# A change to a kernel

A Trainium2 kernel in raw Bass. Each change is traced through the code before it is run; then its result is given, and at the end why.

## The inputs

From the reference program:

~~~python
D_MODEL = 1024
BATCH = 1
SEQ = 1024
DEPTH = 1
DEC_BATCH = 8
DEC_SEQ = 1
PAST_LEN = 2048
PAGE_SIZE = 128
HEAD_DIM = 64
N_HEADS_SB = 8
SB_WIDTH = N_HEADS_SB * HEAD_DIM
SB_BLOCK = 128
SB_BIAS_INIT = -6.0
DIL_CONFIGS = ((128, 1), (512, 4), (2048, 16))
N_DIL_GROUPS = len(DIL_CONFIGS)
HEADS_PER_GROUP = 4
DIL_GROUP_WIDTH = HEADS_PER_GROUP * HEAD_DIM
DIL_WIDTH = N_DIL_GROUPS * DIL_GROUP_WIDTH
IN_SPLITS = (SB_WIDTH,) * 3 + (DIL_WIDTH,) * 3 + (D_MODEL,) * 2
IN_WIDTH = sum(IN_SPLITS)
ROPE_THETA = 10000.0
RMS_EPS = 1e-6
N_EXPERTS = 64
N_EXPERT_GROUPS = 8
TOPK_GROUPS = 4
TOP_K = 8
D_EXPERT = 256
D_SHARED = 256
ROUTED_SCALE = 2.5
MOE_BLOCK_PROMPT = 128
MOE_BLOCK_SAMPLE = 8
kernel_name = 'hybrid_stickbreak_dilated_moe_step'
F32 = jnp.float32
_drawn_inputs = setup_inputs
def setup_inputs(seed: int = 0) -> dict:
    key = jax.random.key(seed)
    ks = iter(jax.random.split(key, 32))
    def nrm(shape, scale=1.0):
        return jax.random.normal(next(ks), shape, jnp.float32) * scale
    def gain(shape):
        return 1.0 + nrm(shape, 0.02)
    n_pages = PAST_LEN // PAGE_SIZE
    n_used = DEC_BATCH * n_pages
    n_pool = n_used + max(1, n_used // 4)
    inp = {}
    inp['x_prompt'] = nrm((BATCH, SEQ, D_MODEL))
    inp['x_sample'] = nrm((DEC_BATCH, DEC_SEQ, D_MODEL))
    inp['cache_sb_kv'] = nrm((DEPTH, n_pool, PAGE_SIZE, 2, N_HEADS_SB, HEAD_DIM))
    inp['page_table'] = jax.random.permutation(next(ks), n_pool)[:n_used].reshape(DEC_BATCH, n_pages).astype(jnp.int32)
    for g, (win, _) in enumerate(DIL_CONFIGS):
        inp['cache_win%d_kv' % g] = nrm((DEPTH, DEC_BATCH, min(win, PAST_LEN), 2, HEADS_PER_GROUP, HEAD_DIM))
    inp['norm1_g'] = gain((DEPTH, D_MODEL))
    inp['w_in'] = nrm((DEPTH, D_MODEL, IN_WIDTH), D_MODEL ** -0.5)
    inp['qn_g'] = gain((DEPTH, HEAD_DIM))
    inp['kn_g'] = gain((DEPTH, HEAD_DIM))
    inp['sb_bias'] = SB_BIAS_INIT + nrm((DEPTH, N_HEADS_SB), 0.1)
    inp['w_br_a'] = nrm((DEPTH, SB_WIDTH, D_MODEL), SB_WIDTH ** -0.5)
    inp['w_br_b'] = nrm((DEPTH, DIL_GROUP_WIDTH, D_MODEL), DIL_GROUP_WIDTH ** -0.5)
    inp['w_out'] = nrm((DEPTH, D_MODEL, D_MODEL), D_MODEL ** -0.5)
    inp['norm2_g'] = gain((DEPTH, D_MODEL))
    inp['w_router'] = nrm((DEPTH, D_MODEL, N_EXPERTS), D_MODEL ** -0.5)
    inp['router_bias'] = nrm((DEPTH, N_EXPERTS), 0.01)
    inp['w_e_gate'] = nrm((DEPTH, N_EXPERTS, D_MODEL, D_EXPERT), D_MODEL ** -0.5)
    inp['w_e_up'] = nrm((DEPTH, N_EXPERTS, D_MODEL, D_EXPERT), D_MODEL ** -0.5)
    inp['w_e_down'] = nrm((DEPTH, N_EXPERTS, D_EXPERT, D_MODEL), D_EXPERT ** -0.5)
    inp['w_s_gate'] = nrm((DEPTH, D_MODEL, D_SHARED), D_MODEL ** -0.5)
    inp['w_s_up'] = nrm((DEPTH, D_MODEL, D_SHARED), D_MODEL ** -0.5)
    inp['w_s_down'] = nrm((DEPTH, D_SHARED, D_MODEL), D_SHARED ** -0.5)
    return inp
def setup_inputs(seed=0):
    import zlib
    import numpy as np
    out = dict(_drawn_inputs(seed))
    spreads = {}
    factors = {'qn_g': 3.554, 'kn_g': 3.178}
    for name, (base, spread) in spreads.items():
        noise = np.random.default_rng([zlib.crc32(name.encode()), seed]).standard_normal(out[name].shape)
        drawn = base * np.exp(spread * noise) if base else spread * noise
        out[name] = __import__('jax').numpy.asarray(drawn.astype(out[name].dtype))
    for name, factor in factors.items():
        out[name] = (out[name] * factor).astype(out[name].dtype)
    return out
~~~

## The kernel

This version passes the check below. Parts that the changes do not touch are left out, as marked.

~~~python
import math
from contextlib import ExitStack
import numpy as np
import concourse.bass as bass
from concourse import mybir
ALU = mybir.AluOpType
ACT = mybir.ActivationFunctionType
F32 = mybir.dt.float32
F32R = mybir.dt.float32r
I32 = mybir.dt.int32
AX_X = mybir.AxisListType.X
P = 128
D = 1024
S = 1024
# ... lines 15 to 29 left out
KC = D // P
# ... lines 31 to 35 left out
DE = 256
BLK = 160
QT = 4
# ... lines 39 to 55 left out
def build(nc, a, o):
# ... lines 57 to 74 left out
    with ExitStack() as ctx:
# ... lines 76 to 81 left out
        ident = sb("ident", [P, P])
        expert_row = sb("expert_row", [1, NBLK + 1], I32)
        slot_info = sb("slot_info", [P, NBLK, 4], I32)
        with ExitStack() as attention:
            turned = attention.enter_context(nc.sbuf_tensor("turned", [P, 20, S], F32))
            phase_project(nc, a, o, scratch, ident, turned)
            branches = ctx.enter_context(ExitStack())
            odT = branches.enter_context(nc.sbuf_tensor("odT", [P, GW // P, T], F32))
            phase_windows(nc, a, o, scratch, ident, turned, odT)
            oT = branches.enter_context(nc.sbuf_tensor("oT", [P, SBH // 2, T], F32))
            phase_stick(nc, a, o, scratch, ident, turned, oT)
# ... lines 93 to 96 left out
            phase_out_route(nc, a, o, scratch, ident, turned, expert_row, slot_info)
        phase_experts(nc, a, o, scratch, ident, expert_row, slot_info)
        phase_finish(nc, a, o, scratch)
def phase_project(nc, a, o, sc, ident, turned):
# ... lines 101 to 118 left out
    with ExitStack() as ctx:
# ... lines 120 to 169 left out
        hT_psum = sem("hT_psum")
# ... lines 171 to 192 left out
        def wait_low(eng, u):
# ... lines 194 to 196 left out
            elif c < POOL_LOW:
# ... lines 198 to 231 left out
        with nc.Block() as block:
            @block.sync
            def _(sp):
# ... lines 235 to 250 left out
                sp.dma_start(ident[:, :], a["ident"]).then_inc(ident_in, 16)
# ... lines 252 to 290 left out
            def _(pool):
# ... lines 292 to 297 left out
                for i in range(NI):
# ... lines 299 to 309 left out
                    pool.tensor_tensor(sqr[:m, :], s_, s_, ALU.mult).then_inc(sqr_ready, 1)
            @block.scalar
            def _(act):
# ... lines 313 to 332 left out
                def take_hT(t):
                    m = rows_of(t)
                    act.wait_ge(hT_psum, t + 1)
# ... lines 336 to 394 left out
            def _(dve):
# ... lines 396 to 400 left out
                def scale_x(t):
# ... lines 402 to 405 left out
                    if t >= 2:
                        dve.wait_ge(hT_psum, t - 1)
                    dve.scalar_tensor_tensor(h[:m, t % 2, :], xin[:m, t % 2, :], r, gain[:m, :], ALU.mult, ALU.mult).then_inc(h_ready, 1)
# ... lines 409 to 413 left out
                def norm(i):
# ... lines 415 to 422 left out
                    chain(dve.tensor_tensor(xh, xh, hrs[:m, :].unsqueeze(2).broadcast_to([m, 8, HD]), ALU.mult))
# ... lines 424 to 427 left out
                    chain(dve.tensor_tensor(xg, xg, gg, ALU.mult))
# ... lines 429 to 433 left out
                    dve.tensor_tensor(ropeA[:m, :].rearrange("p (h d) -> p h d", d=32), x.rearrange("p (h d) -> p h d", d=32), c3, ALU.mult)
                    dve.tensor_tensor(B[:, :, 0, :], x4[:, :, 1, :], s3, ALU.mult)
                    chain(dve.tensor_tensor(B[:, :, 1, :], x4[:, :, 0, :], s3, ALU.mult))
# ... lines 437 to 441 left out
                def score_keys(n):
# ... lines 443 to 448 left out
                    dve.tensor_tensor(prod, kbuf[:, n % NKB], q[:, s % 2, :].unsqueeze(1).broadcast_to([P, GP, SBW]),
                                      ALU.mult).then_inc(s_prod_ready, 1)
# ... lines 451 to 458 left out
                chain(dve.tensor_scalar(qkgain[:, 0, :], qkgain[:, 0, :], HD ** -0.5, None, ALU.mult))
# ... lines 460 to 474 left out
            def _(pe):
                def turn_h(t):
# ... lines 477 to 481 left out
                    for c in range(KC):
                        last = pe.transpose(pH[:, c * P:c * P + m], hv[:, c, :], ident[:m, :m])
                    last.then_inc(hT_psum, 1)
# ... lines 485 to 487 left out
                for i in range(NI + 2):
                    if i < NI:
# ... lines 490 to 495 left out
                        for c in range(KC):
# ... lines 497 to 505 left out
                            elif t == NT - 1:
# ... lines 507 to 510 left out
                    if j >= 0 and items[j]["turned"]:
# ... lines 512 to 517 left out
                        for c in range(4):
                            last = pe.transpose(pT[:, n_turned[j] % 2, c * P:(c + 1) * P],
                                                stage[:, j % NSTAGE, c * P:(c + 1) * P], ident[:, :])
                        last.then_inc(turn_psum, 1)
def phase_stick(nc, a, o, sc, ident, turned, oT):
# ... lines 523 to 526 left out
    for hp in range(SBH // 2):
        for c in range(S // QC):
            top = (c + 1) * QC // P - 1
            for kb in range(top, -1, -1):
                off = max(0, kb * P - c * QC)
                items.append(dict(hp=hp, c=c, kb=kb, off=off, first=kb == top, last=kb == 0, diag=kb * P >= c * QC,
# ... lines 533 to 551 left out
    with ExitStack() as ctx:
# ... lines 553 to 558 left out
        before = sb("before", [P, P])
# ... lines 560 to 621 left out
        with nc.Block() as block:
# ... lines 623 to 639 left out
            def _(dve):
                dve.wait_ge(consts_in, 64)
                dve.tensor_tensor(own_head[:, :], ident[:, 0:HH], ident[:, 32:32 + HH], ALU.add).then_inc(s_mask_ready, 1)
                for b in (2, 3):
                    dve.wait_ge(s_mask_ready, b - 1)
                    dve.tensor_tensor(own_head[:, :], own_head[:, :], ident[:, 32 * b:32 * b + HH], ALU.add).then_inc(s_mask_ready, 1)
                dve.wait_ge(s_mask_ready, 3)
                for i in range(-1, TICKS):
# ... lines 648 to 706 left out
                    if s is not None:
# ... lines 708 to 710 left out
                        dve.tensor_tensor(s_part[:, s % 2, :].rearrange("p (h d) -> p h d", d=HD), s_out.rearrange("p (h d) -> p h d", d=HD),
                                          own_head[:, :].unsqueeze(2).broadcast_to([P, HH, HD]), ALU.mult).then_inc(s_folded, 1)
# ... lines 713 to 715 left out
            def _(pool):
# ... lines 717 to 724 left out
                for i in range(TICKS):
                    if i < NI:
# ... lines 727 to 729 left out
                        if it["diag"]:
                            d = soft[:, i % R, :, off:off + P]
                            pool.tensor_tensor(d, d, before[:, :].unsqueeze(1).broadcast_to([P, 2, P]), ALU.mult).then_inc(soft_masked, 1)
# ... lines 733 to 745 left out
                    if 0 <= j < NI and items[j]["diag"]:
                        pool.wait_ge(prob_ready, j + 1)
                        d = prob[:, j % R, :, items[j]["off"]:items[j]["off"] + P]
                        pool.tensor_tensor(d, d, before[:, :].unsqueeze(1).broadcast_to([P, 2, P]), ALU.mult).then_inc(prob_masked, 1)
# ... lines 750 to 808 left out
            def _(pe):
# ... lines 810 to 812 left out
                for i in range(-1, TICKS):
                    j = i - 3
                    if 0 <= j < NI:
# ... lines 816 to 823 left out
                        if it["first"] and n:
                            pe.wait_ge(out_copied, n)
                        for par in range(2):
                            last = pe.matmul(pO[64 * par:64 * par + 64, off:], v[:, it["kb"], (2 * it["hp"] + par) * HD:(2 * it["hp"] + par + 1) * HD],
                                             prob[:, j % R, par, off:], start=it["first"], stop=it["last"], skip_group_check=True)
# ... lines 829 to 841 left out
                    if 0 <= j < NI:
# ... lines 843 to 849 left out
                        if not it["first"] and prev < QC:
# ... lines 851 to 887 left out
def phase_windows(nc, a, o, sc, ident, turned, odT):
# ... lines 889 to 921 left out
    with ExitStack() as ctx:
# ... lines 923 to 958 left out
        pX = ctx.enter_context(nc.psum_tensor("pX_win", [P, 512], F32))
# ... lines 960 to 1001 left out
        with nc.Block() as block:
# ... lines 1003 to 1048 left out
            def _(pe):
                def sample_values(groups):
                    for g in groups:
                        for h in range(GH):
                            for s in range(NS):
                                dst = pX[:NS, g * GW:(g + 1) * GW] if g < 2 else pO[:NS, (NI - 2) % 2, :GW]
# ... lines 1055 to 1058 left out
                for i in range(-1, STEPS):
# ... lines 1060 to 1071 left out
                    if 0 <= j < NI:
# ... lines 1073 to 1076 left out
                        for h in range(GH):
                            for k in range(nk):
                                last = pe.transpose(pT[:, (h * nk + k) * P:(h * nk + k + 1) * P], e[:, j % ER, h, k * P:(k + 1) * P], ident[:, :])
# ... lines 1080 to 1092 left out
                    if i == ZT - 1:
                        pe.wait_ge(z_ready, NU)
                        pe.transpose(pX[:NR, :P], z[:, :], ident[:, :]).then_inc(zt_psum, 1)
                    if i == ZM:
                        pe.wait_ge(se_ready, 1)
                        pe.transpose(pX[:, :NR], zt[:, :P], ident[:NR, :NR]).then_inc(e_psum, 1)
# ... lines 1099 to 1103 left out
                    for t in tile_at(i, TURN_M):
# ... lines 1105 to 1108 left out
                        for c in range(2):
                            last = pe.transpose(pM[:, c * P:c * P + m], mixed[:m, t % 2, c * P:(c + 1) * P], ident[:m, :m])
# ... lines 1111 to 1143 left out
            def _(dve):
# ... lines 1145 to 1149 left out
                def score(u):
# ... lines 1151 to 1153 left out
                    dve.tensor_tensor(prod[:, u % 2, :], keys[:, s % 2, g * GW:(g + 1) * GW], q[:, s % 2, g * GW:(g + 1) * GW], ALU.mult).then_inc(prod_ready, 1)
# ... lines 1155 to 1158 left out
                for i in range(STEPS):
                    if i < NI:
# ... lines 1161 to 1176 left out
                        dve.tensor_scalar(nmax[:, i % ER, :], packed[:, i % PR, GW:GW + GH], -1.0, None, ALU.mult).then_inc(nmax_ready, 1)
# ... lines 1178 to 1181 left out
                    if i == 0:
                        dve.wait_ge(new_in, 16)
                        chain(dve.tensor_tensor(prodn[:, :], new[:, :DW], new[:, DW:2 * DW], ALU.mult))
# ... lines 1185 to 1187 left out
                    if i == ZT:
                        dve.wait_ge(zt_psum, 1)
                        chain(dve.tensor_copy(zt[:, :P], pX[:NR, :P]))
                        dve.wait_ge(znew_back, 16)
                        chain(dve.tensor_reduce(mde[:, 0:1], zt[:, :], AX_X, ALU.max))
                        dve.tensor_scalar(smax[:, :], mde[:, 0:1], -1.0, None, ALU.mult).then_inc(smax_ready, 1)
# ... lines 1194 to 1196 left out
                    if i == EM:
                        dve.wait_ge(e_psum, 1)
                        dve.wait_ge(em_zero, 1)
                        for s in range(NS):
                            last = dve.tensor_copy(em[:, s, :, s], pX[:, s * 12:(s + 1) * 12])
                        last.then_inc(em_ready, 1)
                    if i == VNEW:
                        dve.wait_ge(mde_back, 16)
                        w3 = mden[:, :, 2:3].broadcast_to([NS, NG * GH, HD])
                        chain(dve.tensor_tensor(vnew[:, :, :].rearrange("p g (h d) -> p (g h) d", d=HD),
                                                new[:, 2 * DW:].rearrange("p (n d) -> p n d", d=HD), w3, ALU.mult))
                    if i == PACK:
                        dve.wait_ge(spv_done, 1)
                        dve.tensor_tensor(s_packed[:, 0:2, :GW], pX[:NS, :].rearrange("p (g n) -> p g n", g=2), vnew[:, 0:2, :], ALU.add)
# ... lines 1211 to 1215 left out
                    for t in tile_at(i, MIX):
# ... lines 1217 to 1219 left out
                        chain(dve.tensor_tensor(wd[:m, :, :], w, comb[:m, t % 2, :, GW + GH:], ALU.mult))
# ... lines 1221 to 1223 left out
                        dve.tensor_tensor(w, w, den[:m, :].unsqueeze(1).broadcast_to([m, NG, GH]), ALU.mult).then_inc(share_ready, 1)
                        if t >= POOL_MIXED:
                            dve.wait_ge(share_ready, t + 1)
                            dve.wait_ge(mixed_ready, t)
                            for g in range(NG):
                                last = dve.tensor_tensor(part[:m, g, :].rearrange("p (h d) -> p h d", d=HD),
                                                         comb[:m, t % 2, g, :GW].rearrange("p (h d) -> p h d", d=HD),
                                                         wg[:m, t % 2, g, :].unsqueeze(2).broadcast_to([m, GH, HD]), ALU.mult)
# ... lines 1232 to 1245 left out
            def _(pool):
# ... lines 1247 to 1256 left out
                def mix(t):
# ... lines 1258 to 1261 left out
                    for g in range(NG):
                        pool.tensor_tensor(part[:m, g, :].rearrange("p (h d) -> p h d", d=HD), comb[:m, t % 2, g, :GW].rearrange("p (h d) -> p h d", d=HD),
                                           wg[:m, t % 2, g, :].unsqueeze(2).broadcast_to([m, GH, HD]), ALU.mult).then_inc(part_step, 1)
# ... lines 1265 to 1283 left out
def phase_gate(nc, a, o, sc, turned, oT, odT):
# ... lines 1285 to 1294 left out
    with ExitStack() as ctx:
# ... lines 1296 to 1322 left out
        with nc.Block() as block:
# ... lines 1324 to 1411 left out
            def _(dve):
# ... lines 1413 to 1425 left out
                for i in range(NI):
# ... lines 1427 to 1435 left out
                    for k in range(2):
                        dve.tensor_tensor(half[:, i % 2, k, :], sig[:, i % 2, k, :], pG[:, i % 2, 2 + k, :NC], ALU.mult).then_inc(half_ready, 1)
# ... lines 1438 to 1443 left out
def phase_out_route(nc, a, o, sc, ident, turned, expert_row, slot_info):
# ... lines 1445 to 1448 left out
    FILL = E * CAP // QT
# ... lines 1450 to 1475 left out
    with ExitStack() as ctx:
# ... lines 1477 to 1496 left out
        before = sb("before_r", [P, P])
        ones = sb("ones_r", [P, P])
        earlier = sb("earlier", [P, EG, EG])
# ... lines 1500 to 1580 left out
        gu_ready = sem("h_gu_ready")
# ... lines 1582 to 1586 left out
        with nc.Block() as block:
            @block.sync
            def _(sp):
# ... lines 1590 to 1601 left out
                sp.dma_start(by_block[:EXTRA, :].rearrange("(n b) x -> b n x", n=QT), fill.unsqueeze(1).broadcast_to([FILL, QT, 2 * BLK])).then_inc(fill_out, 16)
# ... lines 1603 to 1656 left out
            def _(pe):
# ... lines 1658 to 1670 left out
                def turn(u):
# ... lines 1672 to 1675 left out
                    for c in range(KC):
                        last = pe.transpose(pT[:, c * P:c * P + m], h2[:m, u % 2, c * P:(c + 1) * P], ident[:m, :m])
# ... lines 1678 to 1701 left out
                def gate_up(i):
                    n, f = divmod(i, NF)
                    if i == 0:
                        pe.wait_ge(ws_in, 48)
                    if i < 2:
                        pe.wait_ge(x1_ready, NT)
                    else:
                        pe.wait_ge(silu_ready, i - 1)
                    for k in range(2):
                        for c in range(KC):
                            last = pe.matmul(pG[:, i % 2, k, :NC], wgu[:, k, c, f * P:(f + 1) * P], h2T[:, c, n * NC:(n + 1) * NC],
                                             start=(c == 0), stop=(c == KC - 1))
                    last.then_inc(gu_ready, 1)
                for b in range(NT + 3):
# ... lines 1716 to 1723 left out
                    if b >= NT:
                        gate_up(b - NT)
                for i in range(3, NGU - 1):
                    gate_up(i)
                pe.wait_ge(eb_ready, 1)
                pe.matmul(pR[0:1, :NBLK], eb[:NBLK, 1:2], ident[:NBLK, :NBLK], start=True, stop=True).then_inc(eb_psum, 1)
                gate_up(NGU - 1)
                pe.wait_ge(tablef_ready, 1)
                pe.transpose(pT[:, :NBLK], tablef[:, :P], ident[:NBLK, :NBLK])
                pe.transpose(pT[:, P:P + NBLK], tail_rows, ident[:NBLK, :NBLK])
                pe.transpose(pT[:, 2 * P:2 * P + NBLK], slot_weight[:, :P], ident[:NBLK, :NBLK])
                pe.transpose(pT[:, 3 * P:3 * P + NBLK], tail_weight, ident[:NBLK, :NBLK]).then_inc(table_psum, 1)
# ... lines 1736 to 1747 left out
            def _(act):
# ... lines 1749 to 1787 left out
                for i in range(NGU):
                    act.wait_ge(gu_ready, i + 1)
# ... lines 1790 to 1794 left out
            def _(dve):
# ... lines 1796 to 1808 left out
                def choose(t):
# ... lines 1810 to 1820 left out
                    chain(dve.tensor_tensor(eq[:m], eq[:m], earlier[:m], ALU.mult))
                    chain(dve.tensor_tensor(gt[:m], gt[:m], eq[:m], ALU.add))
                    chain(dve.tensor_reduce(rank[:m, :], gt[:m], AX_X, ALU.add))
                    chain(dve.tensor_scalar(gpen[:m, :], rank[:m, :], float(TOPG), -BIG, ALU.is_ge, ALU.mult))
# ... lines 1825 to 1834 left out
                    chain(dve.tensor_tensor(w[:m, t % 2, :], s, mask[:m, t % 2, :], ALU.mult))
                    chain(dve.tensor_reduce(wsum[:m, :], w[:m, t % 2, :], AX_X, ALU.add))
                    chain(dve.reciprocal(wsum[:m, :], wsum[:m, :]))
                    dve.tensor_scalar(w[:m, t % 2, :], w[:m, t % 2, :], wsum[:m, 0:1], 2.5, ALU.mult, ALU.mult).then_inc(weighted, 1)
                    dve.wait_ge(weighted, t + 1)
                def list_pairs(t):
# ... lines 1841 to 1844 left out
                    chain(dve.tensor_tensor(slot[:m, :], slot[:m, :], mask[:m, t % 2, :], ALU.mult))
                    chain(dve.max(d8[:m, :], slot[:m, :]))
                    dve.tensor_scalar(dest[:m, t * TOPK:(t + 1) * TOPK], d8[:m, :], -1.0, None, ALU.add).then_inc(dest_ready, 1)
                    for k in range(TOPK):
                        j = t * TOPK + k
                        last = dve.scalar_tensor_tensor(picked[:m, k, :], slot[:m, :], d8[:m, k:k + 1], w[:m, t % 2, :], ALU.is_equal, ALU.mult,
# ... lines 1851 to 1853 left out
                def count_blocks():
# ... lines 1855 to 1858 left out
                    chain(dve.tensor_tensor_scan(end[:, :], ones[:, :E], nblk[:, :], 0.0, ALU.mult, ALU.add))
                    past, kept, first, row, used = (eb[:, c:c + 1] for c in range(5))
# ... lines 1861 to 1863 left out
                    chain(dve.tensor_tensor(hit[:, :], hit[:, :], end[:, :], ALU.mult))
                    chain(dve.tensor_reduce(first, hit[:, :], AX_X, ALU.max))
                    chain(dve.tensor_scalar(row, past, float(CAP), -float(EXTRA), ALU.mult, ALU.add))
                    chain(dve.tensor_tensor(row, row, number[:, :], ALU.add))
                    chain(dve.tensor_tensor(row, row, first, ALU.subtract))
                    chain(dve.tensor_scalar(used, number[:, :], end[:, E - 1:E], None, ALU.is_lt))
                    chain(dve.tensor_tensor(row, row, used, ALU.mult))
# ... lines 1871 to 1874 left out
                def hidden(i):
                    n, f = divmod(i, NF)
                    dve.wait_ge(silu_ready, i + 1)
                    dve.tensor_tensor(hid[:, f, n * NC:(n + 1) * NC], silu[:, i % 2, :], up[:, i % 2, :], ALU.mult).then_inc(hid_ready, 1)
                chain(dve.memset(one_each, 1.0))
                chain(dve.tensor_tensor_scan(dummy, one_each, one_each, float(T - 1), ALU.mult, ALU.add))
# ... lines 1881 to 1890 left out
                chain(dve.tensor_tensor_scan(base[:, :], ones[:, :E], stride[:, :], float(1 - CAP * BLK), ALU.mult, ALU.add))
# ... lines 1892 to 1894 left out
                for b in range(NT + 4):
# ... lines 1896 to 1901 left out
                    if b < NT:
# ... lines 1903 to 1910 left out
                        dve.scalar_tensor_tensor(h2[:m, b % 2, :].rearrange("p (c q) -> p q c", c=KC), by_chunk(xt), rstd[:m, b:b + 1],
                                                 by_chunk(gain[:m, :]), ALU.mult, ALU.mult).then_inc(h2_ready, 1)
# ... lines 1913 to 1920 left out
                for q in range(QT):
                    dve.tensor_copy(tail_weight[:, q * (BLK - P):(q + 1) * (BLK - P)], slot_weight[:, P:])
                    last = dve.tensor_scalar(tail_rows[:, q * (BLK - P):(q + 1) * (BLK - P)], tablef[:, P:], float(QT), float(q), ALU.mult, ALU.add)
# ... lines 1924 to 1941 left out
def phase_experts(nc, a, o, sc, ident, expert_row, slot_info):
    U = TURN
    NF = DE // P
    TAIL = BLK - P
    QW = D // QT
    JC = KC // QT
    LAG = 2
    FQ = DE // QT
    assert QT * TAIL == P
    h2_quarters = sc["h2"].rearrange("t (q n) -> (t q) n", q=QT)
    x2_quarters = sc["x2"].rearrange("t (q n) -> (t q) n", q=QT)
    w_views = [a[n][0].rearrange("e (p c) f -> e p (c f)", p=P) for n in ("w_e_gate", "w_e_up", "w_e_down")]
    with ExitStack() as ctx:
        sb = lambda name, shape, dt=F32: ctx.enter_context(nc.sbuf_tensor(name, shape, dt))
        sem = sc["semaphore"]
        w = sb("w_e", [P, 2, 3, KC * DE])
        ghi = sb("w_gu_hi", [P, 2, 2, KC, DE], F32R)
        glo = sb("w_gu_lo", [P, 2, 2, KC, DE], F32R)
        whi = sb("w_e_hi", [P, 2, NF * D], F32R)
        wlo = sb("w_e_lo", [P, 2, NF * D], F32R)
        index = sb("index", [P, 2, 2], I32)
        target = sb("target", [P, 2, 4], I32)
        scale = target[:, :, :].bitcast(F32)
        rows = sb("rows", [P, 2, D])
        tail = sb("rows_tail", [P, 2, QW])
        xhi = sb("xT_hi", [P, 2, KC, P], F32R)
        xlo = sb("xT_lo", [P, 2, KC, P], F32R)
        xt = sb("xT_tail", [P, 2, KC, TAIL])
        silu = sb("silu_e", [P, DE])
        hid = sb("hid_e", [P, NF, P])
        silu_q = sb("silu_tail", [P, FQ])
        hid_q = sb("hid_tail_q", [P, FQ])
        hhi = sb("hid_hi", [P, 2, NF, P], F32R)
        hlo = sb("hid_lo", [P, 2, NF, P], F32R)
        hid_t = sb("hid_tail", [P, 2, NF, TAIL])
        y = sb("y_e", [P, D])
        y_tail = sb("y_tail", [P, QW])
        pX = ctx.enter_context(nc.psum_tensor("pX", [P, 2, 512], F32))
        pG = ctx.enter_context(nc.psum_tensor("pG_e", [P, 2, DE], F32))
        pW = ctx.enter_context(nc.psum_tensor("pW_e", [P, 512], F32))
        pH = ctx.enter_context(nc.psum_tensor("pH_e", [P, 512], F32))
        pY = ctx.enter_context(nc.psum_tensor("pY_e", [P, D], F32))
# ... lines 1984 to 1989 stand in the diff
        y_out = sem("e_y_out")
        index_ready = sem("e_index_ready")
        target_ready = sem("e_target_ready")
        x_psum = sem("e_x_psum")
        xhi_ready = sem("e_xhi_ready")
        xlo_ready = sem("e_xlo_ready")
        xt_ready = sem("e_xt_ready")
        ghi_ready = sem("e_ghi_ready")
        glo_ready = sem("e_glo_ready")
        whi_ready = sem("e_whi_ready")
        wlo_ready = sem("e_wlo_ready")
        gu_ready = sem("e_gu_ready")
        gut_ready = sem("e_gut_ready")
        silu_ready = sem("e_silu_ready")
        hid_ready = sem("e_hid_ready")
        hid_q_ready = sem("e_hid_q_ready")
        hT_psum = sem("e_hT_psum")
        hhi_ready = sem("e_hhi_ready")
        silu_q_ready = sem("e_silu_q_ready")
        hlo_ready = sem("e_hlo_ready")
        hid_t_ready = sem("e_hid_t_ready")
        y_ready = sem("e_y_ready")
        y_copied = sem("e_y_copied")
        def seen(it, j, back):
            return not isinstance(it, int) or it * U + j >= back
        with nc.Block() as block:
            def load_last(eng):
                assert T * TOPK > 2 * U * BLK
                return eng.value_load(expert_row[0:1, NBLK:NBLK + 1], min_val=1, max_val=NBLK // U - 2) + 1
            @block.sync
            def _(sp):
                def expert(it, j):
                    return sp.value_load(expert_row[0:1, bass.ds(it * U + j, 1)], min_val=0, max_val=E - 1)
                def load(e, r, k):
                    sp.dma_start(w[:, r, k, :], w_views[k][bass.ds(e, 1)].rearrange("e p n -> (e p) n")).then_inc(w_in[k][r], 16)
                def load_gate_up(it, j):
                    e = expert(it, j)
                    if seen(it, j, 2):
                        sp.wait_ge(gut_ready, it * U + (j - 1))
                        sp.nop(nofuse=True)
                        sp.wait_ge(glo_ready, it * (2 * U) + (2 * j - 2))
                    for k in range(2):
                        load(e, j % 2, k)
                def load_down(it, j):
                    e = expert(it, j)
                    if seen(it, j, 2):
                        sp.wait_ge(y_ready, it * U + (j - 1))
                    load(e, j % 2, 2)
                def body(it):
                    for j in range(U):
                        load_gate_up(it, j)
                        if seen(it, j, 1):
# ... lines 2042 to 2045 left out
                    body(it)
                load_down(last, U - 1)
            @block.gpsimd
            def _(pool):
                def gather(it, j):
                    r = j % 2
                    if seen(it, j, 2):
                        pool.wait_ge(x_psum, it * (3 * U) + 3 * (j - 1))
                    pool.tensor_copy(index[:, r, :], slot_info[:, bass.ds(it * U + j, 1), 0:2]).then_inc(index_ready, 1)
                    pool.wait_ge(index_ready, it * U + (j + 1))
                    pool.nop(nofuse=True)
                    pool.indirect_dma_start(rows[:, r, :], None, sc["h2"], bass.IndirectOffsetOnAxis(ap=index[:, r, 0:1], axis=0)).then_inc(rows_in[r], 16)
                    pool.indirect_dma_start(tail[:, r, :], None, h2_quarters, bass.IndirectOffsetOnAxis(ap=index[:, r, 1:2], axis=0)).then_inc(rows_in[r], 16)
                def aim(it, j):
                    pool.tensor_copy(target[:, j % 2, :], slot_info[:, bass.ds(it * U + j, 1), :]).then_inc(target_ready, 1)
                def scatter(it, j):
                    r = j % 2
                    pool.wait_ge(target_ready, it * U + (j + 1))
                    pool.wait_ge(y_copied, it * (2 * U) + 2 * (j + 1))
                    if seen(it, j, 1):
                        pool.wait_ge(y_out, it * (U * 32) + 32 * j)
                    pool.nop(nofuse=True)
                    pool.indirect_dma_start(sc["x2"], bass.IndirectOffsetOnAxis(ap=target[:, r, 0:1], axis=0), y[:, :], None,
                                            compute_op=ALU.add).then_inc(y_out, 16)
                    pool.indirect_dma_start(x2_quarters, bass.IndirectOffsetOnAxis(ap=target[:, r, 1:2], axis=0), y_tail[:, :], None,
                                            compute_op=ALU.add).then_inc(y_out, 16)
                def body(it, old):
                    for j in range(U):
                        gather(it, j)
                        if old is not None:
                            aim(old, j)
                            scatter(old, j)
                for it in range(LAG):
                    body(it, None)
                last = load_last(pool)
                with pool.Fori(LAG, last + 1) as it:
                    body(it, it - LAG)
                for n in range(LAG):
                    for j in range(U):
                        aim(last - (LAG - 1 - n), j)
                        scatter(last - (LAG - 1 - n), j)
                pool.wait_ge(y_out, last * (U * 32) + U * 32)
# ... lines 2088 to 2113 stand in the diff
                        pe.wait_ge(hid_q_ready, it * U + j)
                    for k in range(2):
                        pe.wait_ge(w_in[k][r], it * (U * 8) + 16 * (j // 2 + 1))
                    for c in range(KC):
                        for q in range(QT):
                            f, h = divmod(q, 2)
                            f0 = c * DE + P * h + f
# ... lines 2121 to 2126 stand in the diff
                        pe.wait_ge(hid_ready, it * U + j)
                    n = 0
                    for c in range(KC):
# ... lines 2130 to 2142 stand in the diff
                    if seen(it, j, 1):
                        pe.wait_ge(hlo_ready, it * U + j)
                        pe.wait_ge(hid_t_ready, it * U + j)
                    for f in range(NF):
                        pe.transpose(hT[:, f, :], hid[:, f, :], ident[:, :])
                    for h in range(2):
                        last = pe.matmul(gT[64 * h:64 * h + 64, :, :], hid_q[:, :], pick[:, h], start=True, stop=True)
                    last.then_inc(hT_psum, 1)
                def down(it, j):
                    r = j % 2
                    pe.wait_ge(hlo_ready, it * U + (j + 1))
                    pe.wait_ge(wlo_ready, it * U + (j + 1))
                    if seen(it, j, 1):
                        pe.wait_ge(y_copied, it * (2 * U) + 2 * j)
                    for h in range(2):
                        n = 0
                        for ht, wt in ((hhi, whi), (hhi, wlo), (hlo, whi)):
                            for f in range(NF):
# ... lines 2161 to 2166 stand in the diff
                            last = pe.matmul(pQ[q * TAIL:(q + 1) * TAIL, :QW], hid_t[:, r, f, :], w[:, r, 2, f * D + q * QW:f * D + (q + 1) * QW],
                                             start=(f == 0), stop=(f == NF - 1))
# ... lines 2169 to 2186 stand in the diff
                    r = j % 2
                    act.wait_ge(w_in[k][r], it * (U * 8) + 16 * (j // 2 + 1))
                    if seen(it, j, 2):
                        act.wait_ge(gu_ready, it * U + (j - 1))
# ... lines 2191 to 2197 stand in the diff
                def w_high(it, j):
                    r = j % 2
                    act.wait_ge(w_in[2][r], it * (U * 8) + 16 * (j // 2 + 1))
                    if seen(it, j, 2):
                        act.wait_ge(y_ready, it * U + (j - 1))
                    act.activation(whi[:, r, :], w[:, r, 2, :], ACT.Copy).then_inc(whi_ready, 1)
                def gate_tail(it, j):
                    act.wait_ge(gut_ready, it * U + (j + 1))
                    if seen(it, j, 1):
                        act.wait_ge(hid_q_ready, it * U + j)
                    act.activation(silu_q[:, :], pW[:, :FQ], ACT.Silu).then_inc(silu_q_ready, 1)
                def gate(it, j):
                    act.wait_ge(gu_ready, it * U + (j + 1))
                    if seen(it, j, 1):
                        act.wait_ge(hid_ready, it * U + j)
                    act.activation(silu[:, :], pG[:, 0, :], ACT.Silu).then_inc(silu_ready, 1)
                def hid_high(it, j):
                    r = j % 2
                    act.wait_ge(hT_psum, it * U + (j + 1))
                    if seen(it, j, 2):
                        act.wait_ge(y_ready, it * U + (j - 1))
                    act.activation(hhi[:, r, :, :], hT, ACT.Copy).then_inc(hhi_ready, 1)
                def put(it, j):
                    act.wait_ge(y_ready, it * U + (j + 1))
                    act.wait_ge(target_ready, it * U + (j + 1))
                    if seen(it, j, 1):
                        act.wait_ge(y_out, it * (U * 32) + 32 * j)
                    act.activation(y[:, :], pY[:, :], ACT.Copy, scale=scale[:, j % 2, 2:3]).then_inc(y_copied, 1)
                    act.activation(y_tail[:, :], pQ[:, :QW], ACT.Copy, scale=scale[:, j % 2, 3:4]).then_inc(y_copied, 1)
                def body(it, which):
                    for j in range(U):
# ... lines 2229 to 2243 stand in the diff
                    rows_high(0, 0, q)
                body(0, "first")
                last = load_last(act)
                with act.Fori(1, last) as it:
                    body(it, "middle")
                body(last, "last")
                put(last, U - 1)
            @block.vector
            def _(dve):
                def gu_low(it, j, k):
                    r = j % 2
                    dve.wait_ge(ghi_ready, it * (2 * U) + (2 * j + k + 1))
                    if seen(it, j, 2):
                        dve.wait_ge(gu_ready, it * U + (j - 1))
                    dve.tensor_tensor(glo[:, r, k, :, :].rearrange("p c f -> p (c f)"), w[:, r, k, :],
                                      ghi[:, r, k, :, :].rearrange("p c f -> p (c f)").bitcast(F32), ALU.subtract).then_inc(glo_ready, 1)
                def rows_low(it, j, q):
                    r = j % 2
                    dve.wait_ge(xhi_ready, it * (2 * U) + (2 * j + q + 1))
                    if seen(it, j, 2):
                        dve.wait_ge(gu_ready, it * U + (j - 1))
                    dve.tensor_tensor(xlo[:, r, 4 * q:4 * q + 4, :], pX[:, q, :].rearrange("p (c t) -> p c t", t=P),
# ... lines 2266 to 2288 stand in the diff
                    r = j % 2
                    dve.wait_ge(hhi_ready, it * U + (j + 1))
                    if seen(it, j, 2):
                        dve.wait_ge(y_ready, it * U + (j - 1))
                    dve.tensor_tensor(hlo[:, r, :, :], hT, hhi[:, r, :, :].bitcast(F32), ALU.subtract).then_inc(hlo_ready, 1)
                    dve.tensor_copy(hid_t[:, r, :, :], gT).then_inc(hid_t_ready, 1)
                def body(it, which):
                    for j in range(U):
# ... lines 2297 to 2314 stand in the diff
                    body(it, "middle")
                body(last, "last")
def phase_finish(nc, a, o, sc):
    sem = sc["semaphore"]
    copied = sem("c_copied")
    with nc.Block() as block:
        @block.sync
        def _(sp):
            sp.dma_start(o[0][0].rearrange("(p n) d -> p (n d)", p=P), sc["x2"][:S, :].rearrange("(p n) d -> p (n d)", p=P)).then_inc(copied, 16)
            sp.dma_start(o[1][:, 0], sc["x2"][S:T, :]).then_inc(copied, 16)
            sp.wait_ge(copied, 32)
_INS = ['x_prompt', 'x_sample', 'cache_sb_kv', 'page_table', 'cache_win0_kv', 'cache_win1_kv', 'cache_win2_kv',
        'norm1_g', 'w_in', 'qn_g', 'kn_g', 'sb_bias', 'w_br_a', 'w_br_b', 'w_out', 'norm2_g', 'w_router', 'router_bias',
        'w_e_gate', 'w_e_up', 'w_e_down', 'w_s_gate', 'w_s_up', 'w_s_down']
_OUTS = ([(1, S, D), (NS, 1, D), (1, 1, S, 2, SBH, HD), (1, NS, 1, 2, SBH, HD)]
         + [s for w in WIN for s in ((1, 1, min(w, S), 2, GH, HD), (1, NS, w, 2, GH, HD))])
def shape_constants():
    c = {}
    i, j = np.arange(P)[:, None], np.arange(P)[None, :]
    c["ident"] = (i == j).astype(np.float32)
    c["ntri"] = -(i >= j).astype(np.float32)
    c["nones"] = -np.ones((P, P), np.float32)
    c["ones"] = np.ones((P, P), np.float32)
    g = np.arange(EG)
    c["earlier"] = np.broadcast_to((g[None, :] < g[:, None]).astype(np.float32), (P, EG, EG)).copy()
    tok = np.arange(NT)[None, :] * P + i
    c["valid"] = (tok < T).astype(np.float32)
    c["tokid"] = tok.astype(np.int32)
    c["turn_first"] = np.broadcast_to(np.arange(0, NBLK, TURN, dtype=np.float32), (P, NBLK // TURN)).copy()
    c["number"] = i.astype(np.float32)
    c["before"] = (i < j).astype(np.float32)
    jj = np.arange(2 * P)[None, :]
    c["band"] = np.where((jj >= i) & (jj <= i + P), 0, -BIG).astype(np.float32)
    share = DIL[2] // (S // P)
    c["pairs"] = np.where((i % share == j % share) & (j <= i), 0, -BIG).astype(np.float32)
    half = HD // 2
    inv = np.float32(10000.0) ** (-np.arange(half, dtype=np.float32) / np.float32(half))
    pos = np.zeros(NT * P, np.float32)
    pos[:S] = np.arange(S)
    pos[S:] = PAST
    ang = pos[:, None] * inv.astype(np.float32)[None, :]
# ... lines 2356 to 2372 left out
~~~

## The check

Each version is built for the chip and then run in the instruction-level simulator with its race detector on. The run must end, and the outputs must be finite and agree with the reference within bounds. A version can fail by a data race, a semaphore race, a deadlock, NaN or inf, wrong values, a read of memory that it has not written, or a refusal by the build. The simulator fills memory that was never written with NaN and refuses most reads of bytes that still belong to an earlier tile.

## Change 1, to the kernel above

~~~diff
--- before.py
+++ after.py
@@ -1984,6 +1984,7 @@
         pQ = ctx.enter_context(nc.psum_tensor("pQ_e", [P, 512], F32))
         hT = pH[:, :NF * P].rearrange("p (f t) -> p f t", f=NF)
         gT = pH[:, NF * P:NF * P + NF * TAIL].rearrange("p (f t) -> p f t", f=NF)
+        xT_turned = pW[:, 2 * FQ:2 * FQ + JC * P].rearrange("p (c n) -> p c n", c=JC)
         pick = ident[:, :].rearrange("p (f h t) -> p h f t", f=NF, h=2)
         w_in = [[sem(f"e_w_in{k}{i}") for i in range(2)] for k in range(3)]
         rows_in = [sem(f"e_rows_in{i}") for i in range(2)]
@@ -2088,26 +2089,26 @@
                 pool.nop(nofuse=True)
             @block.tensor
             def _(pe):
-                def turn_rows(it, j, q):
+                def turn_tail(it, j):
                     r = j % 2
-                    if q == 0:
-                        pe.wait_ge(rows_in[r], it * (U * 16) + 32 * (j // 2 + 1))
-                        if seen(it, j, 1):
-                            pe.wait_ge(xt_ready, it * U + j)
-                    elif q == 1:
-                        if seen(it, j, 1):
-                            pe.wait_ge(xlo_ready, it * (2 * U) + 2 * j)
-                    else:
-                        pe.wait_ge(xlo_ready, it * (2 * U) + (2 * j + 1))
-                    if q < 2:
+                    pe.wait_ge(rows_in[r], it * (U * 16) + 32 * (j // 2 + 1))
+                    if seen(it, j, 1):
+                        pe.wait_ge(xt_ready, it * U + j)
+                    if seen(it, j, 2):
+                        pe.wait_ge(hid_q_ready, it * U + (j - 1))
+                    for c in range(JC):
+                        last = pe.transpose(xT_turned[:, c, :], tail[:, r, c * P:(c + 1) * P], ident[:, :])
+                    last.then_inc(x_psum, 1)
+                def turn_rows(it, j):
+                    r = j % 2
+                    if seen(it, j, 1):
+                        pe.wait_ge(xlo_ready, it * (2 * U) + 2 * j)
+                    for q in range(2):
                         for c in range(4):
                             d0 = (4 * q + c) * P
                             last = pe.transpose(pX[:, q, c * P:(c + 1) * P], rows[:, r, d0:d0 + P], ident[:, :])
-                    else:
-                        for c in range(JC):
-                            last = pe.transpose(pX[:, 0, c * P:(c + 1) * P], tail[:, r, c * P:(c + 1) * P], ident[:, :])
-                    last.then_inc(x_psum, 1)
-                def gate_up(it, j, turn_next):
+                        last.then_inc(x_psum, 1)
+                def gate_up_tail(it, j):
                     r = j % 2
                     pe.wait_ge(xt_ready, it * U + (j + 1))
                     if seen(it, j, 1):
@@ -2121,6 +2122,8 @@
                             last = pe.matmul(pW[q * TAIL:(q + 1) * TAIL, :2 * FQ], xt[:, r, c, :],
                                              w[:, r, 0:2, f0:f0 + P - 1:NF], start=(c == 0), stop=(c == KC - 1))
                     last.then_inc(gut_ready, 1)
+                def gate_up(it, j):
+                    r = j % 2
                     pe.wait_ge(xlo_ready, it * (2 * U) + (2 * j + 2))
                     pe.wait_ge(glo_ready, it * (2 * U) + (2 * j + 2))
                     if seen(it, j, 1):
@@ -2130,13 +2133,7 @@
                         for xs, ws in ((xhi, ghi), (xhi, glo), (xlo, ghi)):
                             last = pe.matmul(pG[:, :, :], xs[:, r, c, :], ws[:, r, :, c, :], start=(n == 0), stop=(n == 3 * KC - 1))
                             n += 1
-                        if c == KC - 1:
-                            last.then_inc(gu_ready, 1)
-                        elif turn_next and c == 1:
-                            turn_rows(it, j + 1, 0)
-                            turn_rows(it, j + 1, 1)
-                        elif turn_next and c == 5:
-                            turn_rows(it, j + 1, 2)
+                    last.then_inc(gu_ready, 1)
                 def turn_hidden(it, j):
                     pe.wait_ge(hid_ready, it * U + (j + 1))
                     pe.wait_ge(hid_q_ready, it * U + (j + 1))
@@ -2161,6 +2158,8 @@
                                 pe.matmul(pY[:, h * 512:(h + 1) * 512], ht[:, r, f, :],
                                           wt[:, r, f * D + h * 512:f * D + (h + 1) * 512], start=(n == 0), stop=(n == 3 * NF - 1))
                                 n += 1
+                def down_tail(it, j):
+                    r = j % 2
                     pe.wait_ge(hid_t_ready, it * U + (j + 1))
                     for f in range(NF):
                         for q in range(QT):
@@ -2169,18 +2168,27 @@
                     last.then_inc(y_ready, 1)
                 def body(it, which):
                     for j in range(U):
-                        gate_up(it, j, which != "last" or j < U - 1)
+                        turn_next = which != "last" or j < U - 1
+                        if turn_next:
+                            turn_tail(it, j + 1)
+                        gate_up_tail(it, j)
+                        if turn_next:
+                            turn_rows(it, j + 1)
+                        gate_up(it, j)
                         if which != "first" or j > 0:
                             down(it, j - 1)
                         turn_hidden(it, j)
-                for q in range(3):
-                    turn_rows(0, 0, q)
+                        if which != "first" or j > 0:
+                            down_tail(it, j - 1)
+                turn_tail(0, 0)
+                turn_rows(0, 0)
                 body(0, "first")
                 last = load_last(pe)
                 with pe.Fori(1, last) as it:
                     body(it, "middle")
                 body(last, "last")
                 down(last, U - 1)
+                down_tail(last, U - 1)
             @block.scalar
             def _(act):
                 def gu_high(it, j, k):
@@ -2191,7 +2199,7 @@
                     act.activation(ghi[:, r, k, :, :].rearrange("p c f -> p (c f)"), w[:, r, k, :], ACT.Copy).then_inc(ghi_ready, 1)
                 def rows_high(it, j, q):
                     r = j % 2
-                    act.wait_ge(x_psum, it * (3 * U) + (3 * j + q + 1))
+                    act.wait_ge(x_psum, it * (3 * U) + (3 * j + q + 2))
                     if seen(it, j, 2):
                         act.wait_ge(gu_ready, it * U + (j - 1))
                     act.activation(xhi[:, r, 4 * q:4 * q + 4, :], pX[:, q, :].rearrange("p (c t) -> p c t", t=P), ACT.Copy).then_inc(xhi_ready, 1)
@@ -2229,15 +2237,16 @@
                         if which != "last" or j < U - 1:
                             rows_high(it, j + 1, 0)
                             rows_high(it, j + 1, 1)
+                        gate_tail(it, j)
+                        if which != "last" or j < U - 1:
                             gu_high(it, j + 1, 0)
-                        gate_tail(it, j)
                         gate(it, j)
                         if which != "last" or j < U - 1:
                             gu_high(it, j + 1, 1)
                         w_high(it, j)
+                        hid_high(it, j)
                         if which != "first" or j > 0:
                             put(it, j - 1)
-                        hid_high(it, j)
                 for k in range(2):
                     gu_high(0, 0, k)
                 for q in range(2):
@@ -2266,23 +2275,26 @@
                                       xhi[:, r, 4 * q:4 * q + 4, :].bitcast(F32), ALU.subtract).then_inc(xlo_ready, 1)
                 def take_tail(it, j):
                     r = j % 2
-                    dve.wait_ge(x_psum, it * (3 * U) + (3 * j + 3))
-                    if seen(it, j, 2):
-                        dve.wait_ge(gut_ready, it * U + (j - 1))
+                    dve.wait_ge(x_psum, it * (3 * U) + (3 * j + 1))
+                    if seen(it, j, 1):
+                        dve.wait_ge(gut_ready, it * U + j)
                     dve.tensor_copy(xt[:, r, :, :].rearrange("p (q c) t -> p q c t", c=JC),
-                                    pX[:, 0, :JC * P].rearrange("p (c q t) -> p q c t", c=JC, q=QT)).then_inc(xt_ready, 1)
+                                    xT_turned.rearrange("p c (q t) -> p q c t", q=QT)).then_inc(xt_ready, 1)
                 def w_low(it, j):
                     r = j % 2
                     dve.wait_ge(whi_ready, it * U + (j + 1))
                     if seen(it, j, 2):
                         dve.wait_ge(y_ready, it * U + (j - 1))
                     dve.tensor_tensor(wlo[:, r, :], w[:, r, 2, :], whi[:, r, :].bitcast(F32), ALU.subtract).then_inc(wlo_ready, 1)
+                def gate_tail(it, j):
+                    if seen(it, j, 1):
+                        dve.wait_ge(hT_psum, it * U + j)
+                    dve.wait_ge(silu_q_ready, it * U + (j + 1))
+                    dve.tensor_tensor(hid_q[:, :], silu_q[:, :], pW[:, FQ:2 * FQ], ALU.mult).then_inc(hid_q_ready, 1)
                 def gate(it, j):
                     if seen(it, j, 1):
                         dve.wait_ge(hT_psum, it * U + j)
                     by_half = lambda ap: ap.rearrange("p (q f) -> p f q", f=NF)
-                    dve.wait_ge(silu_q_ready, it * U + (j + 1))
-                    dve.tensor_tensor(hid_q[:, :], silu_q[:, :], pW[:, FQ:2 * FQ], ALU.mult).then_inc(hid_q_ready, 1)
                     dve.wait_ge(silu_ready, it * U + (j + 1))
                     dve.tensor_tensor(hid[:, :, :], by_half(silu[:, :]), by_half(pG[:, 1, :]), ALU.mult).then_inc(hid_ready, 1)
                 def hid_low(it, j):
@@ -2297,18 +2309,20 @@
                         if which != "last" or j < U - 1:
                             rows_low(it, j + 1, 0)
                             rows_low(it, j + 1, 1)
+                            take_tail(it, j + 1)
+                        gate_tail(it, j)
+                        if which != "last" or j < U - 1:
                             gu_low(it, j + 1, 0)
-                            take_tail(it, j + 1)
                         gate(it, j)
                         if which != "last" or j < U - 1:
                             gu_low(it, j + 1, 1)
                         w_low(it, j)
                         hid_low(it, j)
+                take_tail(0, 0)
                 for k in range(2):
                     gu_low(0, 0, k)
                 for q in range(2):
                     rows_low(0, 0, q)
-                take_tail(0, 0)
                 body(0, "first")
                 last = load_last(dve)
                 with dve.Fori(1, last) as it:
~~~

### Trace

**1. The diff, hunk by hunk.**
- H1: new view `xT_turned = pW[:, 2*FQ : 2*FQ + JC*P]` inside PSUM tensor `pW` ([128, 512] fp32).
- H2 (PE): `turn_rows(q)` splits into `turn_tail` (writes `xT_turned`; waits `rows_in`, `xt_ready`, `hid_q_ready`) and `turn_rows` (writes `pX`; waits `xlo_ready`). The `x_psum` order becomes tail, q0, q1. `gate_up_tail` is split off.
- H3/H4 (PE): `gate_up` holds only the `pG` group; the interleaved turns are removed.
- H5 (PE): `down_tail` (`pQ`, `y_ready`) is split from `down` (`pY`).
- H6 (PE body): turn_tail(j+1), gate_up_tail(j), turn_rows(j+1), gate_up(j), down(j-1), turn_hidden(j), down_tail(j-1).
- H7 (ACT): the `x_psum` wait of `rows_high` goes up by one.
- H8 (ACT body): `gate_tail` before `gu_high(j+1,0)`; `hid_high(j)` before `put(j-1)`.
- H9 (DVE): `take_tail` reads `xT_turned`, with new `x_psum` and `gut_ready` counts; `gate_tail` (`hid_q`) is split from `gate`.
- H10 (DVE body and prologue): `take_tail` and `gate_tail` move ahead of `gu_low`.

Below, n = it·U + j is the block number.

**2. Shapes.** KC = 8, QT = 4, so JC = 2, FQ = 64, TAIL = 32, NF = 2. `xT_turned` is columns 128..383 of `pW`, below 512. The tail matmuls write columns 0..127; ACT reads 0..63 and DVE 64..127. The bytes are disjoint, but 512 fp32 is 2 KiB per partition, one bank, and all users cover 128 partitions. The view `"p c (q t) -> p q c t"` gives [128, 4, 2, 32], the same order as the old `"p (c q t) -> p q c t"`. A PE transpose into PSUM and a DVE read with one PSUM input are legal. No space is added.

**3. `x_psum` counts.** Block n increments to 3n+1 (tail), 3n+2 (q0), 3n+3 (q1). PE alternates turn_tail and turn_rows per block. `take_tail` waits 3n+1; `rows_high` waits 3n+q+2. Both match. Pool's `gather(n)` waits 3(n-1), which is all three turns of block n-2, the last reader of slot n%2. All increments come from PE instructions, and the Trainium skill, "TensorE: Matmul & The Clock Gate", states that matmuls complete in program order. Each value has one meaning.

**4. `pX` reuse.** `turn_rows(m)` waits `xlo_ready >= 2m`: both `rows_low` of block m-1 are done, and each of those waited `xhi_ready`, so ACT's reads are done too. The `rows_in` wait sits in `turn_tail(m)`, earlier on the same sequencer. ACT reading bank q1 while DVE reads bank q0 is a different bank. This is closed by the `xlo_ready` line.

**5. Users of the `pW` bank.** The Trainium skill, "PSUM — Partial Sum Buffer", states that two engines on one bank and quadrant collide even at disjoint columns, reads against reads included. The accesses are:
- A(m): PE `turn_tail(m)` write.
- B(n): PE `gate_up_tail(n)` write.
- C(n): ACT `gate_tail(n)` read of `pW[:, :FQ]`.
- D(n): DVE `gate_tail(n)` read of `pW[:, FQ:2*FQ]`.
- E(m): DVE `take_tail(m)` read of `xT_turned`.

Pair by pair:
- A(m) against E(m-1): `pe.wait_ge(xt_ready, it*U + j)`, value m. Ordered.
- A(m) against C and D(m-2): `hid_q_ready >= m-1`; D waited `silu_q_ready`, so C is covered. C(m-1) waits `gut_ready >= m`, given by B(m-1), which PE issues after A(m). Ordered.
- B(n) against E(n): `xt_ready >= n+1`. B(n) against E(n+1): `take_tail` waits `gut_ready >= it*U + j`, value n+1 for block n+1. Ordered.
- B(n) against D(n-1): `hid_q_ready >= n`. Ordered.
- C(n) against D(n): `silu_q_ready >= n+1`. Ordered.
- C(n) against E(n+1): step 6.

**6. Is ACT's silu read ordered against DVE's tail copy?** Trip n = 0:
- PE: A(0), turn_rows(0), A(1), B(0) (`gut_ready` = 1), turn_rows(1) (`x_psum` = 5, 6).
- ACT: `rows_high(1,0)` waits `x_psum >= 5`, `rows_high(1,1)` waits 6 and raises `xhi_ready` to 4. The next instruction is C(0): `act.wait_ge(gut_ready, 1)`, already met, with no second wait at n = 0.
- DVE: `rows_low(1,1)` waits `xhi_ready >= 4`. Then E(1) waits `x_psum >= 4` and `gut_ready >= 1`, both long met.

E(1) knows of ACT only up to `rows_high(1,1)`. C(0) increments `silu_q_ready`, which DVE first waits on in D(0), after E(1). In the other direction, C(0) waits on nothing from DVE; for n ≥ 1 its wait `hid_q_ready >= n` names D(n-1), which precedes E(n+1) in DVE's queue. ACT has no wait on `xt_ready`. Middle trip n = 5: C(5) waits `gut_ready >= 6`, `hid_q_ready >= 5`; E(6) waits `x_psum >= 19`, `gut_ready >= 6`. Both are released by the same increment and nothing ranks them. In the old code `take_tail` read `pX` bank 0 after `xlo_ready`, so this pair is new. In time, C(n) is short and DVE first runs `rows_low(n+1,1)` over 512 columns, so C often ends first, but no semaphore guarantees it. Only the last block, which has no next tail, is free of the pair. Two engines read one bank and the same quadrants with no order: a bank conflict.

**7. Written bits.** A(n+1) lands in the bank before group B(n) opens, and A(n+2) waits for D(n), after the group closes. B's `start=(c == 0)` clears bits, not data, so `xT_turned` survives until E(n+1). Each q writes its own quadrant, so the four groups stay independent. Values hold.

**8. Deadlock?** Prologue: E(0) needs `x_psum` 1 only. A(1) needs `xt_ready` 1, given by E(0). B(0) needs the same. turn_rows(1) needs `xlo_ready` 2 from the prologue. `gate_up(0)` needs `glo_ready` 2, also prologue. Middle: A(n+1) needs E(n) and D(n-1), both from DVE's trip n-1; E(n) needs B(n-1). `down(n-1)` needs `put(n-2)`, which follows `hid_high(n-1)` in ACT's queue and needs `down_tail(n-2)`, from PE's trip n-1. DVE's `gu_low(n+1,0)` needs `gu_high(n+1,0)`, whose weights need `gut_ready` n and `glo_ready` 2n, already given. `rows_in` for block n+1 depends on Pool's order of gather and scatter; U is left out, but scatters lag by two outer trips and depend only on older blocks. No cycle appears.

**9. `down_tail` moved.** `pQ` of block n-1 is written after `down(n-1)`, which waited `y_copied >= 2(n-1)`, covering both copies of `put(n-2)`. `hid_t` slot (n-1)%2 is rewritten by `hid_low(n+1)` after `y_ready >= n`. `y_ready` still comes from the last matmul, after the `pY` group. `hid_q` writes wait `hT_psum >= n`, and `silu_q` writes wait `hid_q_ready >= n`. These places are covered.

**10. Weighing.** Counts, shapes, slots and the wait graph hold. One fault remains, from step 6: C(n) and E(n+1) access the `pW` bank from ACT and DVE with no ordering, from the first trip on. The Trainium skill does not say whether the detector reports an unordered read pair by semaphore order or only by overlap in time, so a pass stays possible. On the printed lines the forecast is a data race, as a PSUM bank conflict.

Verdict before the run: it fails with a data race (chance of passing: 40 in 100).

### Result

The version failed with a data race.

~~~text
PsumBankConflict: PSUM bank conflict (core 0): DVE READ(pW_e) and the earlier Activation READ(pW_e) both use PSUM bank 3, partitions 0-31, and nothing orders them: the earlier instruction is Activation instruction #863 and engine DVE is only synchronized with Activation instructions through #862.
Prior Instruction I-17669 : ACT Activation wait:S[e_gut_ready]>=1 out=[dt.float32@silu_tail_set:[[64, 128], [1, 64]]] in=[dt.float32@pW_e_set:[[512, 128], [1, 64]], 0, 1, 0] func=ActivationFunctionType.Silu  update:S[e_silu_q_ready]++1
Current Instruction I-17905 : DVE TensorCopy wait:S[e_gut_ready]>=1 out=[dt.float32@xT_tail_set+256:[[512, 128], [1, 256]]] in=[dt.float32@pW_e_set+128:[[512, 128], [32, 4], [128, 2], [1, 32]]]  update:S[e_xt_ready]++1
Prior Instruction Traceback:
  File 
~~~

## Trying a fix

Step 6 found this fault. Activation #863 is the `Silu` read of `pW_e` waiting `e_gut_ready` >= 1; the DVE copy into `e_xt_ready` waits the same count and knows Activation only through #862. `silu_q_ready` must release `take_tail`; C's own `gut_ready` wait then covers PE.

~~~diff
--- before.py
+++ after.py
@@ -2278,5 +2278,5 @@
                     dve.wait_ge(x_psum, it * (3 * U) + (3 * j + 1))
                     if seen(it, j, 1):
-                        dve.wait_ge(gut_ready, it * U + j)
+                        dve.wait_ge(silu_q_ready, it * U + j)
                     dve.tensor_copy(xt[:, r, :, :].rearrange("p (q c) t -> p q c t", c=JC),
                                     xT_turned.rearrange("p c (q t) -> p q c t", q=QT)).then_inc(xt_ready, 1)
~~~

For block m, `silu_q_ready` >= m means that the silu read of block m-1 ended, and that read had waited for `gut_ready` >= m, so both the bank and the `xt` slot are covered. The silu needs only `hid_q_ready` >= m-1, raised in an earlier DVE trip, so the new edge closes no cycle. `silu_q_ready` is raised by one engine in order. The remaining risk is a second fault that the first one hid, chiefly in left-out lines; a pass is likely. Chance of passing: 87 in 100.

The patched version passed the check.

The run confirms that `silu_q_ready` orders the silu read before the tail copy and that no second fault appears in the simulator; the patched version was not run on a chip. The patch cures the fault and gives up only the overlap of those two reads. By the printed waits, DVE's own `gate_tail(it, j)` placed before `take_tail(it, j + 1)` would also order the pair. "needs only `hid_q_ready` >= m-1" is false: that silu also waits for `gut_ready` >= m. The replaced wait had already asked that count of `take_tail`, so the new edge still closes no cycle.

## Why change 1 failed

The deciding rule comes from the Trainium skill, "PSUM — Partial Sum Buffer": two engines on one bank and quadrant collide even at disjoint columns, reads included. In the passing kernel `take_tail` read `pX`, behind `rows_low`'s `xhi_ready` waits, and did not touch the bank of `pW`.

On a chip, that page states overlapping reads raise `PSUM_COLLISION` and return wrong data; whether these two overlap in time is not run.

The trace in hindsight. Step 6 decided it and holds. Step 8 rested on the left-out value of U and the left-out SP loop lines; the patched version's pass shows no deadlock there. The doubt in step 10 is settled: the message says "nothing orders them", so the detector goes by synchronisation, not overlap in time. The trace named no second fault, and the run of the patched version showed none.

To carry over. When a new view is packed into spare columns of a PSUM bank, list every engine that touches the bank and find a semaphore chain for each cross-engine pair of accesses that share a 32-partition quadrant, read against read included; a producer increment that two readers both wait for does not by itself order them.
